# A change to a kernel

A Trainium2 kernel in Tile. Each change is traced through the code before it is run; then its result is given, and at the end why.

## The inputs

From the reference program:

~~~python
D_MODEL = 1024
BATCH = 1
SEQ = 256
DEPTH = 2
N_MIXERS = 2
N_HEADS = 16
HEAD_DIM = D_MODEL // N_HEADS
BLOCK_Q = 128
POOL_WINDOWS = (2, 4, 8, 16)
N_POOL_GROUPS = len(POOL_WINDOWS)
POOL_GROUP = D_MODEL // N_POOL_GROUPS
D_FF = 2816
PLE_DIM = 256
EPS = 1e-6
kernel_name = "hybrid_stickbreak_pool_macaron"
_drawn_inputs = setup_inputs
def setup_inputs(seed: int = 0) -> dict:
    key = jax.random.key(seed)
    ks = iter(jax.random.split(key, 32))
    n_a = (DEPTH + 1) // 2
    n_b = DEPTH // 2
    f32 = jnp.float32
    def w(shape, fan_in):
        return jax.random.normal(next(ks), shape, f32) * fan_in ** -0.5
    def gain(shape):
        return 1.0 + 0.05 * jax.random.normal(next(ks), shape, f32)
    return {
        "x": jax.random.normal(next(ks), (BATCH, SEQ, D_MODEL), f32),
        "p": jax.random.normal(next(ks), (DEPTH, BATCH, SEQ, PLE_DIM), f32),
        "norm_ffn1": gain((DEPTH, D_MODEL)),
        "w_ffn1_gu": w((DEPTH, D_MODEL, 2 * D_FF), D_MODEL),
        "w_ffn1_down": w((DEPTH, D_FF, D_MODEL), D_FF),
        "norm_mix": gain((DEPTH, D_MODEL)),
        "w_qkv": w((n_a, D_MODEL, 3 * D_MODEL), D_MODEL),
        "q_norm": gain((n_a, HEAD_DIM)),
        "k_norm": gain((n_a, HEAD_DIM)),
        "w_o": w((n_a, D_MODEL, D_MODEL), D_MODEL),
        "w_pool_in": w((n_b, D_MODEL, D_MODEL), D_MODEL),
        "w_pool_grp": w((n_b, N_POOL_GROUPS, POOL_GROUP, POOL_GROUP), POOL_GROUP),
        "pool_scale": gain((n_b, D_MODEL)),
        "norm_ffn2": gain((DEPTH, D_MODEL)),
        "w_ffn2_gu": w((DEPTH, D_MODEL, 2 * D_FF), D_MODEL),
        "w_ffn2_down": w((DEPTH, D_FF, D_MODEL), D_FF),
        "norm_ple": gain((DEPTH, D_MODEL)),
        "w_ple_gate": w((DEPTH, D_MODEL, D_MODEL), D_MODEL),
        "w_ple_proj": w((DEPTH, PLE_DIM, D_MODEL), PLE_DIM),
    }
def setup_inputs(seed=0):
    import zlib
    import numpy as np
    out = dict(_drawn_inputs(seed))
    spreads = {}
    factors = {'q_norm': 4.678,
     'k_norm': 5.097,
     'norm_ffn2': 2.755,
     'norm_ple': 24.031,
     'pool_scale': 3.589}
    for name, (base, spread) in spreads.items():
        noise = np.random.default_rng([zlib.crc32(name.encode()), seed]).standard_normal(out[name].shape)
        drawn = base * np.exp(spread * noise) if base else spread * noise
        out[name] = __import__('jax').numpy.asarray(drawn.astype(out[name].dtype))
    for name, factor in factors.items():
        out[name] = (out[name] * factor).astype(out[name].dtype)
    return out
~~~

## The kernel

This version passes the check below. Parts that the changes do not touch are left out, as marked.

~~~python
from contextlib import ExitStack
import numpy as np
import concourse.bacc as bacc
import concourse.bass as bass
import concourse.tile as tile
from concourse import mybir
from concourse._compat import with_exitstack
from concourse.bass_utils import run_bass_kernel_spmd
F32 = mybir.dt.float32
F32R = mybir.dt.float32r
AF = mybir.ActivationFunctionType
ALU = mybir.AluOpType
P = 128
D = 1024
S = 256
DEPTH = 2
NC = D // P
DFF = 2816
NFF = DFF // P
NPAIR = 8
EPS = 1e-6
FIRST = ((0, 1), (1, 2), (2, 4), (4, 6), (6, 8))
MASKED = -float(2.0**100)
UNIT = 16 * P
WINDOWS = (2, 4, 8, 16)
PAD = 16
G_NORM = 0
G_POOL = 64
G_QK = 72
G_COLS = 74
UNITS_FFN = NFF + NFF // 2
UNITS_PLE = 5
# ... lines 33 to 48 stand in the diff
    ("mixer", 0): "ppppapvp",
    ("ffn2", 0): "apppvavv",
    ("ple", 0): "paaaaaaa",
    ("ffn1", 1): "ppvvpppv",
# ... lines 53 to 70 stand in the diff
    PSUM = bass.MemoryType.PSUM
    const = ctx.enter_context(tc.tile_pool(name="const", bufs=1))
    wpool = ctx.enter_context(tc.tile_pool(name="wpool", bufs=3))
# ... lines 74 to 80 stand in the diff
        return f"{s}_{uid[0]}"
    def bank(tag):
        return psum.tile([P, 512], F32, tag=tag, bufs=bufs_of[tag], name=name(tag))
# ... lines 84 to 90 stand in the diff
        return ap.bitcast(F32)
    def dup(ap):
        return ap.unsqueeze(1).to_broadcast([P, 2, S])
    raw, split = {}, {}
    def load(u):
        if u >= UNITS or u in raw:
            return
        t = wpool.tile([P, UNIT], F32, tag="raw", name=name("raw"))
        if u == 0:
            for a, b in FIRST:
                lo, hi = (G_COLS if a else 0) + a * S, G_COLS + b * S
                nc.sync.dma_start(gx[:, lo:hi], gxT[:, lo:hi])
                c = slice(a * UNIT // 8, b * UNIT // 8)
# ... lines 104 to 109 left out
        raw[u] = t
    def divide(u, only=None):
# ... lines 112 to 116 left out
                wpool.tile([P, UNIT], F32R, tag="wh", name=name("wh")),
                wpool.tile([P, UNIT], F32R, tag="wl", name=name("wl")),
            )
        h, lo = split[u]
        pieces, on_dve, on_pool = SPLIT.get(u, (2, 0, 0))
        cuts = [(i * UNIT // pieces, (i + 1) * UNIT // pieces) for i in range(pieces)]
        if u == 0:
            cuts = [(a * UNIT // 8, b * UNIT // 8) for a, b in FIRST]
        for i, (a, b) in enumerate(cuts):
# ... lines 126 to 132 left out
            eng = nc.gpsimd if i >= len(cuts) - on_pool else nc.vector
            eng.tensor_sub(lo[:, c], raw[u][:, c], f(h[:, c]))
    newest = [0]
    def unit(u):
        newest[0] = u
        for v in range(u, u + 4):
            load(v)
        divide(u)
        divide(u + 1)
        return split[u]
    def ahead():
        divide(newest[0] + 2)
    def tile_of(u0, i):
        h, lo = unit(u0 + i // 16)
        c = slice((i % 16) * P, (i % 16 + 1) * P)
        return h[:, c], lo[:, c]
    def mm3(out, w, x, start, stop):
        (wh, wl), (xh, xl) = w, x
        mm(out, wh, xh, start, False)
        mm(out, wh, xl, False, False)
        mm(out, wl, xh, False, stop)
    means = const.tile([P, S], F32R, name="means")
    meanw = means[:, :P]
    nc.vector.memset(f(means), 1.0 / D)
    gx = act.tile([P, G_COLS + NC * S], F32, name="gx")
    g = gx[:, :G_COLS]
    x = gx[:, G_COLS:].rearrange("p (c s) -> p c s", c=NC)
# ... lines 160 to 175 stand in the diff
    band = const.tile([P, 4, P + PAD + P], F32R, name="band")
    band_low = const.tile([P, 4, PAD], F32R, name="band_low")
    def mixer_constants():
        def build(dst, fills):
            t = tmp.tile([P, P + PAD], F32, tag="cb", bufs=1, name=name("cb"))[:, :P]
            nc.gpsimd.memset(t, fills[0])
            for pat, op, fill in fills[1:]:
# ... lines 183 to 186 left out
            for d in dst:
                nc.gpsimd.tensor_copy(d, t)
        build([ident], [1.0, (-1, ALU.is_ge, 0.0), (1, ALU.is_ge, 0.0)])
# ... lines 190 to 217 left out
    acc = r = None
    def begin_norm():
        nonlocal xx, xh, xl, acc
        xx = act.tile([P, 2, NC, S], F32R, tag="xx", bufs=2, name=name("xx"))
        xh, xl = xx[:, 0], xx[:, 1]
        acc = tmp.tile([P, S], F32, tag="acc", name=name("acc"))
    def norm_chunk(which, layer, d, first, pooled=False, squares=True, sqs=None):
# ... lines 225 to 230 left out
        if first:
            nc.gpsimd.tensor_mul(acc, x[:, d], x[:, d])
        elif squares:
            last = d == (1 if pooled else NC - 1)
            on = SQUARE[sqs][d] if sqs is not None else "p"
            tag = "sq" + on
            sq = tmp.tile([P, S], F32, tag=tag, bufs=1, name=name("sq"))
            if on == "a":
                nc.scalar.activation(sq, x[:, d], AF.Square)
            else:
                (nc.gpsimd if on == "p" else nc.vector).tensor_mul(sq, x[:, d], x[:, d])
            (nc.vector if last else nc.gpsimd).tensor_add(acc, acc, sq)
    def rsqrt_newton(y, v, bias, w, tag):
        t = tmp.tile([P, w], F32, tag=tag + "t", name=name("t"))
        nc.vector.tensor_mul(t, y, y)
# ... lines 246 to 252 stand in the diff
        al = tmp.tile([P, S], F32R, tag="al", bufs=1, name=name("al"))
        with tc.high_priority():
            last = nc.scalar.activation(ah, acc, AF.Copy)
# ... lines 256 to 264 stand in the diff
                tables = nc.scalar.preload_act_table_set("natural_log_exp_and_others")
            with tc.issue_after(tables.ins):
# ... lines 267 to 284 stand in the diff
        two = isinstance(out, list)
        for i in halves:
            dst = out[i][:, :S] if two else out[:, i * S : (i + 1) * S]
            for k in order:
                mm3(
# ... lines 290 to 299 stand in the diff
            self.banks = [next_bank(), next_bank()]
        def step(self, n=NC):
            for k in self.order[self.done :][:n]:
# ... lines 303 to 308 stand in the diff
            opening = opening or Opening(u0, (xh, xl), list(range(NC)))
            opening.step()
            statistics()
        with tc.tile_pool(name=name("ffn"), bufs=1) as pool:
            hx = pool.tile([P, 2, NFF, S], F32R, name=name("hx"))
            hh, hl = hx[:, 0], hx[:, 1]
            def gated(j, ps):
                s = tmp.tile([P, S], F32, tag="s", name=name("s"))
# ... lines 317 to 319 left out
                nc.scalar.activation(hh[:, j], s, AF.Copy)
                nc.vector.tensor_sub(hl[:, j], s, f(hh[:, j]))
            waiting = list(enumerate(opening.banks)) if n else []
# ... lines 323 to 325 left out
            for j in range(opened, NFF):
# ... lines 327 to 336 left out
                waiting.append((j, ps))
# ... lines 338 to 344 left out
                ahead()
                if j == 4 and aside is not None:
# ... lines 347 to 349 left out
            for d in range(NC):
                ps = next_bank()
                for k in range(NFF):
                    w = tile_of(u0 + NFF, d * NFF + k)
                    mm3(ps[:, :S], w, (hh[:, k], hl[:, k]), k == 0, k == NFF - 1)
                t = tmp.tile([P, S], F32, tag="s", name=name("s"))
                with tc.high_priority():
                    nc.vector.scalar_tensor_tensor(
                        out=t, in0=ps[:, :S], scalar=0.5, in1=r_ffn, op0=ALU.mult, op1=ALU.mult
                    )
# ... lines 360 to 460 stand in the diff
                    ks = slice(kt * P, kt * P + P)
                    z = z.rearrange("p (a b) -> p a b", a=2)[:, :, : keys[1]]
                    mm(z, kh[:, ks], q[:, :, kt * P :], True, False)
                    mm(z, kh[:, ks], ql[:, :, kt * P :], False, False)
# ... lines 465 to 484 stand in the diff
                for part in (sph, spl):
                    mm(za[:, :, P:], neg, pair(part, late_keys), False, False)
# ... lines 487 to 598 stand in the diff
        with tc.tile_pool(name=name("pool"), bufs=1) as pool:
# ... lines 600 to 623 stand in the diff
                    c = slice((2 * gi + half) * P, (2 * gi + half + 1) * P)
                    o = half * S
                    first = ps[:, o : o + P + PAD]
                    mm(first, uh[:, 0, c], band[:, gi, : P + PAD], half == 0, False)
                    mm(first, ul[:, 0, c], band[:, gi, : P + PAD], False, False)
                    mm(ps[:, o : o + PAD], uh[:, 0, c], band_low[:, gi], False, False)
                    mm(ps[:, o + P : o + S], uh[:, 1, c], band[:, gi, P + PAD :], False, False)
                    mm(
                        ps[:, o + P : o + S], ul[:, 1, c], band[:, gi, P + PAD :], False, half == 1
                    )
                h = pool.tile([P, 2, S], F32R, tag="ph", bufs=4, name=name("ph"))
                lo = pool.tile([P, 2, S], F32R, tag="pl", bufs=4, name=name("pl"))
                v = ps.rearrange("p (a b) -> p a b", a=2)
                with tc.high_priority():
                    nc.scalar.activation(h, v, AF.Copy)
                    nc.vector.tensor_sub(lo, v, f(h))
                parts[gi] = (h, lo)
            def group(gi):
                ps = next_bank()
                wh, wl = unit(ug)
                h, lo = parts[gi]
                for half in range(2):
                    for k in range(2):
                        c0 = (gi * 2 + k) * S + half * P
                        c = slice(c0, c0 + P)
                        mm3(
                            ps[:, half * S : (half + 1) * S], (wh[:, c], wl[:, c]),
                            (h[:, k], lo[:, k]), k == 0, k == 1,
                        )
                for half in range(2):
                    d = 2 * gi + half
                    with tc.high_priority():
                        nc.vector.scalar_tensor_tensor(
                            out=x[:, d], in0=ps[:, half * S : (half + 1) * S],
                            scalar=g[:, G_POOL + d : G_POOL + d + 1], in1=x[:, d],
                            op0=ALU.mult, op1=ALU.add,
                        )
# ... lines 661 to 679 stand in the diff
            opening.step(1)
            group(1)
            opening.step(1)
            group(0)
        return ug + 1, opening
    eh = el = None
    def load_embedding(layer):
        nonlocal eh, el
        p = wpool.tile([P, 2, S], F32, tag="raw", name=name("p"))
        nc.sync.dma_start(p, pT[:, layer])
        eh = act.tile([P, 2, S], F32R, tag="eh", name=name("eh"))
        el = act.tile([P, 2, S], F32R, tag="el", name=name("el"))
        nc.scalar.activation(eh, p, AF.Copy)
# ... lines 693 to 702 stand in the diff
                        c = slice(c0, c0 + P)
                        mm3(
                            ps[:, half * S : (half + 1) * S], (wh[:, c], wl[:, c]),
                            (eh[:, k], el[:, k]), k == 0, k == 1,
                        )
                nc.scalar.activation(
                    proj[:, 2 * i : 2 * i + 2].rearrange("p a b -> p (a b)"), ps, AF.Copy
                )
        return proj, some
    def embed(u0, proj, after):
        xs = (xh, xl)
        opening = Opening(u0, xs, list(range(NC)))
        first = opening.banks
        opening.step(5)
        statistics()
# ... lines 718 to 720 left out
        half = S // 2
        for i in range(4):
# ... lines 723 to 727 left out
            parts = [(0, 2, 0, S)]
            if after is None and i == 3:
                parts = [(0, 1, 0, S), (1, 1, 0, half), (1, 1, half, S)]
# ... lines 731 to 748 left out
    with tc.manual_schedule(engines={mybir.EngineType.PE, mybir.EngineType.SP}):
# ... lines 750 to 755 left out
        for layer in range(DEPTH):
            def rest_of_squares():
                for d in range(4, NC):
                    sq = tmp.tile([P, S], F32, tag="sqv", bufs=1, name=name("sq"))
                    nc.vector.tensor_mul(sq, x[:, d], x[:, d])
                    nc.vector.tensor_add(acc, acc, sq)
            def aside():
                loaded = load_embedding(layer)
                with tc.issue_after(loaded.ins):
                    if layer == 0:
                        mixer_constants()
                    else:
                        pool_constants()
            def norm_after(which, layer, part):
                return lambda d, first: norm_chunk(which, layer, d, first, sqs=part)
            u = ffn(
# ... lines 772 to 784 stand in the diff
                u = ffn(
                    2 * layer + 1, u, norm_after(3, layer, ("ffn2", layer)), opening=opening
                )
                if layer + 1 < DEPTH:
                    u = embed(u, proj, norm_after(0, layer + 1, ("ple", layer)))
                else:
                    u = embed(u, proj, None)
        assert u == UNITS
def _tiles(w):
    k, m = w.shape
    return w.reshape(k // P, P, m // P, P).transpose(2, 1, 0, 3)
def _pairs(w, order=None):
    t = _tiles(w)
    if order is not None:
        t = t[order]
    n = t.shape[0] // 2
    return t.reshape(n, 2, P, -1).transpose(0, 2, 1, 3).reshape(n, P, UNIT)
def _stream(tiles):
    flat = tiles.transpose(1, 0, 2).reshape(P, -1, UNIT)
    return flat.transpose(1, 0, 2)
def _embed_unit(w):
    return w.reshape(2, P, D).transpose(1, 0, 2).reshape(1, P, UNIT)
def _by_chunk(unit):
    return unit.reshape(1, P, 2, NC, P).transpose(0, 1, 3, 2, 4).reshape(1, P, UNIT)
def _ffn_units(gu, down):
    order = [t + half * NFF for t in range(NFF) for half in range(2)]
    return [_pairs(gu, order), _stream(_tiles(down).reshape(NC, P, -1))]
def _weights(a):
    parts = []
    for i in range(DEPTH):
        parts += _ffn_units(a["w_ffn1_gu"][i], a["w_ffn1_down"][i])
        if i == 0:
# ... lines 817 to 829 stand in the diff
            parts.append(w.transpose(3, 0, 2, 1, 4).reshape(4, P, UNIT))
            w = a["w_pool_grp"][i // 2]
            parts.append(w.reshape(4, 2, P, S).transpose(2, 0, 1, 3).reshape(1, P, UNIT))
        parts += _ffn_units(a["w_ffn2_gu"][i], a["w_ffn2_down"][i])
        parts.append(_pairs(a["w_ple_gate"][i]))
    return np.ascontiguousarray(np.concatenate(parts, axis=0))
def _gains(a):
    cols = []
    for n in ("norm_ffn1", "norm_mix", "norm_ffn2", "norm_ple"):
        which = ("norm_ffn1", "norm_mix", "norm_ffn2", "norm_ple").index(n)
        assert which * DEPTH * NC == len(cols)
        order = a[n].reshape(DEPTH * NC, P)
        cols += [order[i] for i in range(DEPTH * NC)]
    cols += list(a["pool_scale"][0].reshape(NC, P))
    for n in ("q_norm", "k_norm"):
        cols.append(np.concatenate([a[n][0], a[n][0]]))
    return np.ascontiguousarray(np.stack(cols, axis=1))
# ... lines 847 to 867 left out
~~~

## The check

Each version is built for the chip and then run in the instruction-level simulator with its race detector on. The run must end, and the outputs must be finite and agree with the reference within bounds. A version can fail by a data race, a semaphore race, a deadlock, NaN or inf, wrong values, a read of memory that it has not written, or a refusal by the build. The simulator fills memory that was never written with NaN and refuses most reads of bytes that still belong to an earlier tile. Tile gives a tile its slot at its first write; tiles of one tag take their slots in the order in which the code first writes them, while other ready work may be reordered; a deadlock over slots is found when the kernel is built. The race detector takes semaphore waits and drains, with what follows from them, as order. Queue order serves between TensorE's matmuls and transposes, except in the row-tile case below; on another engine it does not order a compute instruction's write after an earlier compute instruction's read, whatever the distance. It also counts as data races, when nothing orders them, two engines on one PSUM bank and 32-partition quadrant, reads included; two matmuls from different row tiles of one tiling mode into one bank and quadrant; and two Pool instructions in which different Q7 cores both read or both write the same 16 partitions, the cores being counted from each operand's start partition. A wait on an engine's compute instruction covers its earlier compute instructions. Most reads of SBUF or PSUM bytes last written under another tensor's name are refused, padding included.

## Change 1, to the kernel above

~~~diff
--- before.py
+++ after.py
@@ -33,16 +33,16 @@
 UNITS = (2 * UNITS_FFN + UNITS_PLE) * DEPTH + 16 + 5
 SPLIT = {
     0: (4, 0, 0), 1: (4, 0, 4), 2: (4, 1, 0), 3: (4, 2, 1), 30: (4, 0, 3), 31: (2, 0, 1),
-    32: (2, 0, 2), 34: (4, 0, 4), 35: (4, 0, 4), 36: (2, 0, 1), 37: (4, 1, 2), 38: (2, 0, 2),
-    41: (4, 0, 4), 42: (4, 0, 3), 43: (4, 0, 3), 44: (4, 0, 4), 45: (4, 0, 3), 46: (4, 0, 3),
-    47: (4, 0, 4), 48: (4, 1, 3), 49: (4, 0, 0), 50: (4, 0, 0), 51: (4, 0, 0), 52: (4, 0, 1),
-    53: (4, 0, 4), 55: (4, 0, 4), 80: (4, 0, 0), 81: (4, 1, 3), 82: (4, 0, 4), 83: (4, 1, 0),
-    84: (4, 1, 0), 85: (4, 0, 0), 86: (4, 0, 0), 87: (4, 0, 0), 88: (4, 0, 0), 89: (4, 0, 0),
-    90: (4, 0, 0), 91: (4, 0, 0), 117: (2, 0, 1), 119: (2, 0, 1), 120: (4, 0, 1),
-    121: (4, 0, 0), 122: (4, 0, 0), 123: (4, 0, 0), 124: (4, 0, 0), 125: (4, 0, 0),
-    126: (4, 0, 0), 127: (4, 0, 0), 129: (4, 0, 0), 130: (4, 0, 0), 131: (4, 0, 0),
-    156: (4, 0, 0), 157: (2, 0, 1), 158: (2, 0, 1), 159: (2, 0, 1), 160: (4, 1, 2),
-    161: (4, 0, 4), 162: (4, 0, 4),
+    32: (2, 0, 2), 33: (4, 0, 0), 34: (4, 0, 0), 35: (4, 0, 0), 36: (4, 0, 0), 37: (4, 0, 0),
+    38: (4, 0, 0), 39: (4, 0, 0), 40: (4, 0, 0), 41: (4, 0, 0), 42: (4, 0, 0), 43: (4, 0, 0),
+    44: (4, 0, 0), 45: (4, 0, 0), 46: (4, 0, 0), 47: (4, 0, 0), 48: (4, 0, 0), 49: (4, 0, 0),
+    50: (4, 0, 0), 51: (4, 0, 0), 52: (4, 0, 0), 53: (4, 0, 0), 55: (4, 0, 0), 80: (4, 0, 0),
+    81: (4, 1, 3), 82: (4, 0, 4), 83: (4, 1, 0), 84: (4, 1, 0), 85: (4, 0, 0), 86: (4, 0, 0),
+    87: (4, 0, 0), 88: (4, 0, 0), 89: (4, 0, 0), 90: (4, 0, 0), 91: (4, 0, 0), 117: (2, 0, 1),
+    119: (2, 0, 1), 120: (4, 0, 1), 121: (4, 0, 0), 122: (4, 0, 0), 123: (4, 0, 0),
+    124: (4, 0, 0), 125: (4, 0, 0), 126: (4, 0, 0), 127: (4, 0, 0), 129: (4, 0, 0),
+    130: (4, 0, 0), 131: (4, 0, 0), 156: (4, 0, 0), 157: (2, 0, 1), 158: (2, 0, 1),
+    159: (2, 0, 1), 160: (4, 1, 2), 161: (4, 0, 4), 162: (4, 0, 4),
 }
 SQUARE = {
     ("ffn1", 0): "aavvavpv",
@@ -53,18 +53,12 @@
     ("mixer", 1): "aaaaaapa",
     ("ffn2", 1): "ppppapvv",
 }
-SP_HIGH = ("vv", "vv", "vv", "vv", "vv", "vv", "aa", "va")
-SP_LOW = ("pv", "pp", "pp", "pp", "pp", "pp", "ps", "pv")
-W_HIGH = ("vv", "vv", "vv", "vv", "vv", "vv", "vv", "av")
-W_LOW = ("ps", "ps", "pv", "pv", "ps", "ps", "ps", "pv")
-SQ_LOW = "vppvvvvv"
-K_LOW = "pvvvppvv"
-URGENT = ("exp", "o", "pw", "qk", "sp")
-ITER = "G Q0 N A S C Q1 X"
-DRAIN = (
-    "W00 W03 G4 W02 N S5 C6 W01 W04 W10 W11 W12 W13 G5 "
-    "S6 C7 W20 W21 G6 W14 W05 S7 W25 W06 W15 G7 W16 W23 W24"
-)
+HEADS = """
+q00 q01 q02 q03 q04 q05 N q06 q07 k00 k01 k02 k03 k04 k05 k06 k07
+v00 v01 v02 v03 T0 v04 v05 C0 v06 v07 q10 q11 S0 T1 q12 q13 C1 G0 q14 q15 q16 q17
+S1 T2 k10 k11 C2 G1 k12 k13 k14 k15 S2 T3 k16 k17 C3 G2 v10 v11 v12 v13 S3 T4 v14 v15 C4 G3
+v16 v17 E0 E1 S4 T5 W0 E2 C5 G4 E3 W1 S5 T6 W2 C6 G5 W3 W4 S6 T7 W5 C7 G6 W6 S7 G7 W7
+"""
 @with_exitstack
 def trunk(ctx: ExitStack, tc: tile.TileContext, gxT, pT, wts, outT):
     nc = tc.nc
@@ -74,7 +68,7 @@
     act = ctx.enter_context(tc.tile_pool(name="act", bufs=1))
     tmp = ctx.enter_context(tc.tile_pool(name="tmp", bufs=2))
     psum = ctx.enter_context(tc.tile_pool(name="psum", bufs=1, space=PSUM))
-    bufs_of = {"mm": 3, "z": 3, "st": 1, "o": 1}
+    bufs_of = {"mm": 4, "z": 2, "st": 1, "o": 1}
     uid = [0]
     def name(s):
         uid[0] += 1
@@ -84,7 +78,7 @@
     turn = [0]
     def next_bank():
         turn[0] += 1
-        return bank("z" if turn[0] % 2 else "mm")
+        return bank("z" if turn[0] % 3 == 1 else "mm")
     def mm(out, lhsT, rhs, start, stop):
         nc.tensor.matmul(out, lhsT, rhs, start=start, stop=stop, skip_group_check=True)
     def f(ap):
@@ -160,16 +154,13 @@
     load(0)
     meanc = const.tile([P, 1], F32, name="meanc")
     nc.vector.memset(meanc, 1.0 / D)
-    blkw = const.tile([P, P], F32R, name="blkw")
-    nc.gpsimd.memset(f(blkw), 0.0)
-    for i in range(2):
-        nc.gpsimd.memset(f(blkw[64 * i : 64 * i + 64, 64 * i : 64 * i + 64]), 1.0 / 64)
     warm = bank("o")
     for _ in range(18):
         mm(warm[:, :S], meanw, means, True, True)
     eps = const.tile([P, 1], F32, name="eps")
     nc.gpsimd.memset(eps, EPS)
     ident = const.tile([P, P], F32R, name="ident")
+    identity = f(ident)
     tri = const.tile([P, P], F32R, name="tri")
     neg = const.tile([P, P], F32R, name="neg")
     mask = const.tile([P, 2, P], F32R, name="mask")
@@ -246,7 +237,7 @@
         nc.vector.scalar_tensor_tensor(out=t, in0=v, scalar=bias, in1=t, op0=ALU.add, op1=ALU.mult)
         nc.vector.tensor_scalar(out=t, in0=t, scalar1=-0.5, scalar2=1.5, op0=ALU.mult, op1=ALU.add)
         nc.vector.tensor_mul(y, y, t)
-    def statistics(columns=False):
+    def statistics():
         nonlocal r
         st = bank("st")
         ah = tmp.tile([P, S], F32R, tag="ah", bufs=1, name=name("ah"))
@@ -256,9 +247,6 @@
             nc.vector.tensor_sub(al, acc, f(ah))
         mm(st[:, :S], meanw, ah, True, False)
         mm(st[:, :S], meanw, al, False, True)
-        if columns:
-            for t in range(2):
-                mm(st[:, S + t : S + t + 1], acc[:, t * P : (t + 1) * P], meanc, True, True)
         r = tmp.tile([P, S], F32, tag="r", name=name("r"))
         with tc.high_priority():
             with tc.issue_after(last.ins):
@@ -267,18 +255,6 @@
                 nc.scalar.activation(r, st[:, :S], AF.Ln, bias=eps)
             nc.scalar.activation(r, r, AF.Exp, scale=-0.5)
             rsqrt_newton(r, st[:, :S], EPS, S, "r")
-        if not columns:
-            return None
-        ms = st[:, S : S + 2]
-        rc = tmp.tile([P, 2], F32, tag="rc", bufs=1, name="rc")
-        nc.scalar.activation(rc, ms, AF.Ln, bias=eps)
-        nc.scalar.activation(rc, rc, AF.Exp, scale=-0.5)
-        rsqrt_newton(rc, ms, EPS, 2, "rc")
-        epsms = tmp.tile([P, S], F32, tag="epsms", bufs=1, name="epsms")
-        nc.vector.tensor_scalar(
-            out=epsms, in0=st[:, :S], scalar1=EPS, scalar2=EPS, op0=ALU.add, op1=ALU.mult
-        )
-        return rc, epsms
     def project(u, out, src, order=range(NC), halves=(0, 1), start=None, stop=None):
         start = order[0] if start is None else start
         stop = order[-1] if stop is None else stop
@@ -290,10 +266,6 @@
                     dst, tile_of(u, i * 8 + k), (src[0][:, k], src[1][:, k]),
                     (two or i == 0) and k == start, k == stop,
                 )
-    def project_late(u, out, src, order, late):
-        a, b = order[: NC - late], order[NC - late :]
-        project(u, out, src, a, start=order[0], stop=order[-1])
-        project(u, out, src, b, start=order[0], stop=order[-1])
     class Opening:
         def __init__(self, u0, src, order):
             self.us, self.src, self.order, self.done = (u0, u0 + 1), src, order, 0
@@ -303,6 +275,38 @@
                 for u, out in zip(self.us, self.banks):
                     project(u, out, self.src, (k,), start=self.order[0], stop=self.order[-1])
                 self.done += 1
+    def project_tokens(u0, ps, chunks):
+        for k in chunks:
+            wh, wl = unit(u0 + k // 4)
+            w = slice(k % 4 * 512, k % 4 * 512 + 512)
+            for t in range(2):
+                c = slice(t * P, (t + 1) * P)
+                mm(ps[t], xh[:, k, c], wh[:, w], k == 0, False)
+                mm(ps[t], xh[:, k, c], wl[:, w], False, False)
+                mm(ps[t], xl[:, k, c], wh[:, w], False, k == NC - 1)
+    def token_scales():
+        st = bank("st")
+        for t in range(2):
+            mm(st[:, t : t + 1], acc[:, t * P : (t + 1) * P], meanc, True, True)
+        rc = tmp.tile([P, 2], F32, tag="rc", bufs=1, name=name("rc"))
+        epsms = tmp.tile([P, 2], F32, tag="epsms", bufs=1, name=name("epsms"))
+        with tc.high_priority():
+            nc.scalar.activation(rc, st[:, :2], AF.Ln, bias=eps)
+            nc.scalar.activation(rc, rc, AF.Exp, scale=-0.5)
+            nc.vector.tensor_scalar(
+                out=epsms, in0=st[:, :2], scalar1=EPS, scalar2=EPS, op0=ALU.add, op1=ALU.mult
+            )
+            rsqrt_newton(rc, st[:, :2], EPS, 2, "rc")
+        return rc, epsms
+    def keep_tokens(high, low, ps, rc):
+        with tc.high_priority():
+            for t in range(2):
+                scale = rc[:, t : t + 1]
+                nc.scalar.activation(high[:, t], ps[t], AF.Copy, scale=scale)
+                nc.vector.scalar_tensor_tensor(
+                    out=low[:, t], in0=ps[t], scalar=scale, in1=f(high[:, t]),
+                    op0=ALU.mult, op1=ALU.subtract,
+                )
     def ffn(n, u0, last_norm, aside=None, before=None, opening=None):
         opened = 2 if n else 0
         if n:
@@ -360,101 +364,83 @@
                     nc.vector.tensor_add(x[:, d], x[:, d], t)
                     last_norm(d, d == 0)
         return u0 + UNITS_FFN
-    def attention(u0, layer):
-        uqk = [u0, u0 + 1] + [u0 + j for j in range(6, 12)]
-        uv, uo = u0 + 2, u0 + 12
+    def attention(u0, layer, embedding):
+        ue, uo = u0 + 12, u0 + 13
         with tc.tile_pool(name=name("attn"), bufs=1) as pool:
             v = act.tile([P, 2, 2, D], F32R, tag="xx", bufs=2, name="v")
             vh, vl = v[:, 0], v[:, 1]
             oh = pool.tile([P, NC, S], F32R, name="oh")
             ol = pool.tile([P, NC, S], F32R, name="ol")
-            gq = tmp.tile([P, 1], F32, tag="gq", bufs=1, name="gq")
-            nc.vector.tensor_scalar_mul(gq, g[:, G_QK : G_QK + 1], 0.125)
-            gk = g[:, G_QK + 1 : G_QK + 2]
+            gk = tmp.tile([P, 1], F32, tag="gk", bufs=1, name="gk")
+            nc.vector.tensor_scalar_mul(gk, g[:, G_QK : G_QK + 1], 0.125)
+            nc.vector.tensor_mul(gk, gk, g[:, G_QK + 1 : G_QK + 2])
             late_keys, all_keys = (slice(0, S), P), (slice(S, S + 512), S)
             def pair(t, keys):
                 c, n = keys
                 return t[:, c].rearrange("p (a b) -> p a b", b=n)
-            def urgent(what):
-                return tc.high_priority() if what in URGENT else ExitStack()
-            def copy(engine, out, v):
-                if engine == "a":
-                    nc.scalar.activation(out, v, AF.Copy)
-                else:
-                    nc.vector.tensor_copy(out, v)
-            def low(engine, out, v, h, c):
-                mid = (c.start + c.stop) // 2
-                cuts = [c] if engine in "pv" else [slice(c.start, mid), slice(mid, c.stop)]
-                for i, c in enumerate(cuts):
-                    eng = nc.gpsimd if engine == "p" or engine == "s" and i else nc.vector
-                    eng.tensor_sub(out[:, c], v[:, c], f(h[:, c]))
-            sph, spl, wh_, wl_ = (
-                pool.tile([P, S + 512], F32R, name=n) for n in ("sph", "spl", "pwh", "pwl")
+            sph, spl, wh_, wl_, sp, w = (
+                pool.tile([P, S + 512], F32R if n[-1] in "hl" else F32, name=n)
+                for n in ("sph", "spl", "pwh", "pwl", "spv", "pwv")
             )
-            qk, zs = {}, {}
             blocks = []
             for i in range(2):
                 t = [pool.tile([P, 2, S], F32R, name=f"{n}{i}") for n in ("qh", "ql")]
-                for v in t:
-                    nc.gpsimd.memset(f(v[64:, 0]), 0.0)
-                    nc.gpsimd.memset(f(v[:64, 1]), 0.0)
+                for q in t:
+                    nc.gpsimd.memset(f(q[64:, 0]), 0.0)
+                    nc.gpsimd.memset(f(q[:64, 1]), 0.0)
                 blocks.append(t)
-            def heads_qk(j, ps=None, halves=(0, 1)):
-                ps = bank("mm") if ps is None else ps
-                if j == 0:
-                    project_late(uqk[j], ps, (xh, xl), list(range(NC)), 1)
-                else:
-                    project(uqk[j], ps, (xh, xl), halves=halves)
-                return ps
-            def square_qk(j, ps):
-                sq = pool.tile([P, 512], F32, tag="qksq", name=name("qksq"))
-                h = pool.tile([P, 512], F32R, tag="sqh", name=name("sqh"))
-                lo = pool.tile([P, 512], F32R, tag="sql", name=name("sql"))
-                with urgent("sq"):
-                    nc.scalar.activation(h, ps, AF.Square)
-                    nc.scalar.activation(sq, ps, AF.Square)
-                    low(SQ_LOW[j], lo, sq, h, slice(0, 512))
-                return h, lo
-            def norm_qk(j, ps, sq):
-                ms = bank("st")
-                mm(ms, blkw, sq[0], True, False)
-                mm(ms, blkw, sq[1], False, True)
-                v = pool.tile([P, 512], F32, tag="qkv", name=name("qkv"))
-                nc.vector.tensor_add(
-                    v.rearrange("p (a b) -> p a b", a=2), ms.rearrange("p (a b) -> p a b", a=2),
-                    dup(epsms),
-                )
-                y = pool.tile([P, 512], F32, tag="qky", name=name("qky"))
-                nc.scalar.activation(y, v, AF.Ln)
-                nc.scalar.activation(y, y, AF.Exp, scale=-0.5)
-                t = pool.tile([P, 512], F32, tag="qkt", name=name("qkt"))
-                nc.vector.tensor_mul(t, y, y)
-                nc.vector.scalar_tensor_tensor(
-                    out=t, in0=t, scalar=-0.5, in1=v, op0=ALU.mult, op1=ALU.mult
-                )
-                nc.vector.scalar_tensor_tensor(
-                    out=y, in0=t, scalar=1.5, in1=y, op0=ALU.add, op1=ALU.mult
-                )
-                for i, gain in enumerate((gq, gk)):
-                    c = slice(i * S, (i + 1) * S)
-                    nc.vector.scalar_tensor_tensor(
-                        out=y[:, c], in0=ps[:, c], scalar=gain, in1=y[:, c],
-                        op0=ALU.mult, op1=ALU.mult,
-                    )
+            normed, qk, zs, ob = {}, {}, {}, []
+            def normalize(what, ps, epsms):
+                ms = pool.tile([P, 2, 8], F32, tag="ms", name=name("ms"))
+                rs = pool.tile([P, 2, 8], F32, tag="rs", name=name("rs"))
+                y = pool.tile([P, 2, 512], F32, tag="y", bufs=3, name=name("y"))
+                with tc.high_priority():
+                    for t in range(2):
+                        sq = pool.tile([P, 8, 64], F32, tag="qksq", name=name("qksq"))
+                        nc.scalar.activation(
+                            sq, ps[t].rearrange("p (a b) -> p a b", a=8), AF.Square
+                        )
+                        nc.vector.reduce_sum(out=ms[:, t], in_=sq, axis=mybir.AxisListType.X)
+                        nc.vector.tensor_scalar(
+                            out=ms[:, t], in0=ms[:, t], scalar1=1.0 / 64,
+                            scalar2=epsms[:, t : t + 1], op0=ALU.mult, op1=ALU.add,
+                        )
+                    m, r_ = (a.rearrange("p a b -> p (a b)") for a in (ms, rs))
+                    nc.scalar.activation(r_, m, AF.Ln)
+                    nc.scalar.activation(r_, r_, AF.Exp, scale=-0.5)
+                    rsqrt_newton(r_, m, 0.0, 16, "rs")
+                    for t in range(2):
+                        nc.vector.tensor_mul(
+                            y[:, t].rearrange("p (a b) -> p a b", a=8),
+                            ps[t].rearrange("p (a b) -> p a b", a=8),
+                            rs[:, t].unsqueeze(2).to_broadcast([P, 8, 64]),
+                        )
+                normed[what] = y
+            def transpose(j):
+                st = bank("st")
+                c = slice(j % 4 * P, j % 4 * P + P)
+                for i, what in enumerate("qk"):
+                    for t in range(2):
+                        o = (2 * i + t) * P
+                        nc.tensor.transpose(
+                            st[:, o : o + P], normed[what, j // 4][:, t, c], identity
+                        )
                 q, ql = blocks[j % 2]
                 kh = pool.tile([P, S], F32R, tag="kh", bufs=2, name=name("kh"))
                 kl = pool.tile([P, S], F32R, tag="kl", bufs=2, name=name("kl"))
-                with urgent("qk"):
-                    nc.scalar.activation(kh, y[:, S:], AF.Copy)
-                    (nc.gpsimd if K_LOW[j] == "p" else nc.vector).tensor_sub(kl, y[:, S:], f(kh))
+                with tc.high_priority():
+                    nc.scalar.activation(kh, st[:, S:], AF.Copy, scale=gk)
+                    nc.vector.scalar_tensor_tensor(
+                        out=kl, in0=st[:, S:], scalar=gk, in1=f(kh),
+                        op0=ALU.mult, op1=ALU.subtract,
+                    )
                     for a in range(2):
                         b = slice(64 * a, 64 * a + 64)
-                        nc.scalar.activation(q[b, a], y[b, :S], AF.Copy)
-                        nc.vector.tensor_sub(ql[b, a], y[b, :S], f(q[b, a]))
+                        nc.scalar.activation(q[b, a], st[b, :S], AF.Copy)
+                        nc.vector.tensor_sub(ql[b, a], st[b, :S], f(q[b, a]))
                 qk[j] = (q, ql, kh, kl)
             def scores(j):
                 q, ql, kh, kl = qk.pop(j)
-                sp = pool.tile([P, S + 512], F32, tag="sp", name=name("sp"))
                 zs[j] = []
                 for kt, keys in ((1, late_keys), (0, all_keys)):
                     z = bank("z")
@@ -465,20 +451,18 @@
                     mm(z, kl[:, ks], q[:, :, kt * P :], False, False)
                     mm(z[:, :, :P], ident, mask, False, True)
                     zs[j].append((z, keys))
-                    e = pool.tile([P, 2, keys[1]], F32, tag=f"e{kt}", name=name("e"))
-                    with urgent("e"):
+                    e = pair(sp, keys)
+                    c = keys[0]
+                    with tc.high_priority():
                         nc.scalar.activation(e, z, AF.Abs)
                         nc.scalar.activation(e, e, AF.Exp, scale=-1.0)
                         nc.scalar.activation(e, e, AF.Ln, bias=1.0)
-                    with urgent("sp"):
                         nc.vector.scalar_tensor_tensor(
-                            out=pair(sp, keys), in0=z, scalar=0.0, in1=e, op0=ALU.max, op1=ALU.add
+                            out=e, in0=z, scalar=0.0, in1=e, op0=ALU.max, op1=ALU.add
                         )
-                        copy(SP_HIGH[j][1 - kt], sph[:, keys[0]], sp[:, keys[0]])
-                    with urgent("spl"):
-                        low(SP_LOW[j][1 - kt], spl, sp, sph, keys[0])
+                        nc.vector.tensor_copy(sph[:, c], sp[:, c])
+                        nc.vector.tensor_sub(spl[:, c], sp[:, c], f(sph[:, c]))
             def stick(j):
-                w = pool.tile([P, S + 512], F32, tag="w", name=name("w"))
                 (zl, _), (za, _) = zs[j]
                 for part in (sph, spl):
                     mm(zl, tri, pair(part, late_keys), False, part is spl)
@@ -487,112 +471,64 @@
                 for part in (sph, spl):
                     mm(za, tri, pair(part, all_keys), False, part is spl)
                 for z, keys in zs.pop(j):
-                    with urgent("exp"):
+                    c = keys[0]
+                    with tc.high_priority():
                         nc.scalar.activation(pair(w, keys), z, AF.Exp)
-                    c = keys[0]
-                    with urgent("pw"):
-                        copy(W_HIGH[j][0 if keys is late_keys else 1], wh_[:, c], w[:, c])
-                        low(W_LOW[j][0 if keys is late_keys else 1], wl_, w, wh_, c)
+                        nc.vector.tensor_copy(wh_[:, c], w[:, c])
+                        nc.vector.tensor_sub(wl_[:, c], w[:, c], f(wh_[:, c]))
             def gather(j):
                 o = bank("o")
                 c = slice(j * P, (j + 1) * P)
                 o3 = o.rearrange("p (a b) -> p a b", a=2)
-                for t, keys in ((0, all_keys), (1, late_keys)):
+                for t, keys in ((1, late_keys), (0, all_keys)):
                     dst = o3[:, :, t * P :]
-                    mm(dst, vh[:, t, c], pair(wh_, keys), t == 0, False)
+                    mm(dst, vh[:, t, c], pair(wh_, keys), t == 1, False)
                     mm(dst, vh[:, t, c], pair(wl_, keys), False, False)
-                    mm(dst, vl[:, t, c], pair(wh_, keys), False, t == 1)
+                    mm(dst, vl[:, t, c], pair(wh_, keys), False, t == 0)
                 for a in range(2):
                     rows = slice(64 * a, 64 * a + 64)
                     src = o[rows, a * S : (a + 1) * S]
-                    with urgent("o"):
+                    with tc.high_priority():
                         nc.scalar.activation(oh[rows, j], src, AF.Copy)
                         nc.vector.tensor_sub(ol[rows, j], src, f(oh[rows, j]))
-            def values_product(k, vb):
-                wh, wl = unit(uv + k // 2)
-                for t in range(2):
-                    c = slice(t * P, (t + 1) * P)
-                    for half in range(2):
-                        w = slice((k % 2) * D + half * 512, (k % 2) * D + half * 512 + 512)
-                        mm(vb[t][half], xh[:, k, c], wh[:, w], k == 0, False)
-                        mm(vb[t][half], xh[:, k, c], wl[:, w], False, False)
-                        mm(vb[t][half], xl[:, k, c], wh[:, w], False, k == NC - 1)
-            ps = heads_qk(0)
-            rc, epsms = statistics(columns=True)
-            sq = square_qk(0, ps)
-            ps1 = heads_qk(1)
-            vb = [[bank("z"), bank("z")], [bank("z"), bank("o")]]
-            for k in range(NC):
-                values_product(k, vb)
-                if k == 1:
-                    norm_qk(0, ps, sq)
-                    sq = square_qk(1, ps1)
-            for t in range(2):
-                for half in range(2):
-                    c = slice(half * 512, half * 512 + 512)
-                    nc.scalar.activation(vh[:, t, c], vb[t][half], AF.Copy, scale=rc[:, t : t + 1])
-                    nc.vector.scalar_tensor_tensor(
-                        out=vl[:, t, c], in0=vb[t][half], scalar=rc[:, t : t + 1],
-                        in1=f(vh[:, t, c]), op0=ALU.mult, op1=ALU.subtract,
+            def w_o(k):
+                wh, wl = unit(uo + k // 2)
+                if k == 0:
+                    ob.extend(bank("mm") for _ in range(4))
+                for m in range(NC):
+                    c = slice((k % 2) * D + m * P, (k % 2) * D + (m + 1) * P)
+                    mm3(
+                        ob[m // 2][:, (m % 2) * S : (m % 2 + 1) * S], (wh[:, c], wl[:, c]),
+                        (oh[:, k], ol[:, k]), k == 0 and m % 2 == 0, k == NC - 1,
                     )
-            ahead()
-            ps = ps1
-            for j in range(2, NPAIR):
-                nxt = bank("mm")
-                for step in ITER.split():
-                    if step[0] == "Q":
-                        heads_qk(j, nxt, (int(step[1]),))
-                    elif step == "G" and j >= 4:
-                        gather(j - 4)
-                    elif step == "S" and j >= 3:
-                        stick(j - 3)
-                    elif step == "N":
-                        norm_qk(j - 1, ps, sq)
-                    elif step == "C":
-                        scores(j - 2)
-                    elif step == "X":
-                        sq_next = square_qk(j, nxt)
-                    elif step == "A":
-                        ahead()
-                ps, sq = nxt, sq_next
-            src = (oh, ol)
-            ob = {}
-            def w_o(u, *order):
-                if u not in ob:
-                    ob[u] = bank("mm")
-                project(uo + u, ob[u], src, order, start=0, stop=7)
-            done = {0: [], 1: [], 2: []}
-            for step in DRAIN.split():
-                n = [int(c) for c in step[1:]]
-                if step[0] == "W":
-                    w_o(*n)
-                    done[n[0]].append(n[1])
-                elif step[0] == "N":
-                    norm_qk(NPAIR - 1, ps, sq)
+            banks, rc, epsms = [], None, None
+            for step in HEADS.split():
+                what, n = step[0], step[1:]
+                if what in "qkv":
+                    group = "qkv".index(what) + 3 * int(n[0])
+                    k = int(n[1])
+                    if k == 0:
+                        banks = [bank("mm"), bank("mm")]
+                    project_tokens(u0 + 2 * group, banks, (k,))
+                    if k == NC - 1 and what == "v":
+                        c = slice(int(n[0]) * 512, int(n[0]) * 512 + 512)
+                        keep_tokens(vh[:, :, c], vl[:, :, c], banks, rc)
+                    elif k == NC - 1:
+                        normalize((what, int(n[0])), banks, epsms)
+                elif what == "N":
+                    rc, epsms = token_scales()
+                elif what == "E":
+                    embedding(int(n), tag="st")
                 else:
-                    {"G": gather, "S": stick, "C": scores}[step[0]](*n)
+                    {"T": transpose, "C": scores, "S": stick, "G": gather, "W": w_o}[what](int(n))
             begin_norm()
-            def residual(u, halves):
-                for d, ps in zip((2 * u, 2 * u + 1), halves):
-                    nc.vector.tensor_add(x[:, d], x[:, d], ps)
+            for d in range(NC):
+                with tc.high_priority():
+                    nc.vector.tensor_add(
+                        x[:, d], x[:, d], ob[d // 2][:, (d % 2) * S : (d % 2 + 1) * S]
+                    )
                     norm_chunk(2, layer, d, d == 0, sqs=("mixer", 0))
-            for u in range(3):
-                w_o(u, *[k for k in range(NC) if k not in done[u]])
-                residual(u, (ob[u][:, :S], ob[u][:, S:]))
-            last = [bank("z"), bank("z")]
-            project(uo + 3, last, src)
-            residual(3, [t[:, :S] for t in last])
-        return u0 + 16
-    def token_scales():
-        st = bank("st")
-        for t in range(2):
-            mm(st[:, t : t + 1], acc[:, t * P : (t + 1) * P], meanc, True, True)
-        rc = tmp.tile([P, 2], F32, tag="rc", bufs=1, name=name("rc"))
-        with tc.high_priority():
-            nc.scalar.activation(rc, st[:, :2], AF.Ln, bias=eps)
-            nc.scalar.activation(rc, rc, AF.Exp, scale=-0.5)
-            rsqrt_newton(rc, st[:, :2], EPS, 2, "rc")
-        return rc
+        return u0 + 17
     def pooling(u0, layer, embedding):
         u0, ug = u0 + 1, u0 + 5
         order = [6, 7, 4, 5, 2, 3, 0, 1]
@@ -600,24 +536,6 @@
             uh = pool.tile([P, 2, D], F32R, name="uh")
             ul = pool.tile([P, 2, D], F32R, name="ul")
             parts = {}
-            def values(half, ps, chunks):
-                for k in chunks:
-                    wh, wl = unit(u0 + 2 * (1 - half) + k // 4)
-                    w = slice(k % 4 * 512, k % 4 * 512 + 512)
-                    for t in range(2):
-                        c = slice(t * P, (t + 1) * P)
-                        mm(ps[t], xh[:, k, c], wh[:, w], k == 0, False)
-                        mm(ps[t], xh[:, k, c], wl[:, w], False, False)
-                        mm(ps[t], xl[:, k, c], wh[:, w], False, k == NC - 1)
-            def keep(half, ps, rc):
-                c = slice(half * 512, half * 512 + 512)
-                with tc.high_priority():
-                    for t in range(2):
-                        nc.scalar.activation(uh[:, t, c], ps[t], AF.Copy, scale=rc[:, t : t + 1])
-                        nc.vector.scalar_tensor_tensor(
-                            out=ul[:, t, c], in0=ps[t], scalar=rc[:, t : t + 1],
-                            in1=f(uh[:, t, c]), op0=ALU.mult, op1=ALU.subtract,
-                        )
             def pool_window(gi):
                 ps = next_bank()
                 for half in range(2):
@@ -661,19 +579,20 @@
                         norm_chunk(2, layer, d, d == 6, pooled=True, sqs=("mixer", 1))
             embedding(0, 1, 2, 3)
             a = [next_bank(), next_bank()]
-            values(1, a, range(5))
-            rc = token_scales()
-            values(1, a, range(5, NC))
-            keep(1, a, rc)
+            project_tokens(u0 + 0, a, range(5))
+            rc, _ = token_scales()
+            project_tokens(u0 + 0, a, range(5, NC))
+            keep_tokens(uh[:, :, 512:], ul[:, :, 512:], a, rc)
             b = [next_bank(), next_bank()]
-            values(0, b, range(2))
+            project_tokens(u0 + 2, b, range(2))
             pool_window(3)
             pool_window(2)
-            values(0, b, range(2, NC))
-            keep(0, b, rc)
+            project_tokens(u0 + 2, b, range(2, NC))
+            keep_tokens(uh[:, :, :512], ul[:, :, :512], b, rc)
             begin_norm()
             group(3)
             group(2)
+            ahead()
             pool_window(1)
             pool_window(0)
             opening = Opening(ug + 1, (xh, xl), order)
@@ -693,10 +612,10 @@
         return nc.gpsimd.tensor_sub(el, p, f(eh))
     def embedding_of(u0, pool):
         proj = pool.tile([P, NC, S], F32, name=name("proj"))
-        def some(*which):
+        def some(*which, tag=None):
             for i in which:
                 wh, wl = unit(u0)
-                ps = next_bank()
+                ps = bank(tag) if tag else next_bank()
                 for half in range(2):
                     for k in range(2):
                         c0 = k * D + (2 * i + half) * P
@@ -772,13 +691,10 @@
                 2 * layer, u, norm_after(1, layer, ("ffn1", layer)), aside,
                 None if layer else rest_of_squares,
             )
-            if layer == 0:
-                u = attention(u, layer)
             with tc.tile_pool(name=name("embed"), bufs=1) as pool:
                 if layer == 0:
-                    proj, embedding = embedding_of(u, pool)
-                    embedding(0, 1, 2, 3)
-                    u, opening = u + 1, None
+                    proj, embedding = embedding_of(u + 12, pool)
+                    u, opening = attention(u, layer, embedding), None
                 else:
                     proj, embedding = embedding_of(u, pool)
                     u, opening = pooling(u, layer, embedding)
@@ -817,13 +733,11 @@
             parts[:1] = [_by_chunk(parts[0][:1]), parts[0][1:]]
         if i % 2 == 0:
             w = a["w_qkv"][i // 2]
-            order = [t + half * NC for t in range(NC) for half in range(2)]
-            qk = _pairs(w[:, : 2 * D], order)
-            parts.append(qk[:2])
-            parts.append(w[:, 2 * D :].reshape(4, 2, P, D).transpose(0, 2, 1, 3).reshape(4, P, UNIT))
-            parts.append(qk[2:])
-            parts.append(_pairs(a["w_o"][i // 2]))
+            w = w.reshape(2, 4, P, 3, 2, 512).transpose(4, 3, 0, 2, 1, 5)
+            parts.append(w.reshape(12, P, UNIT))
             parts.append(_embed_unit(a["w_ple_proj"][i]))
+            w = a["w_o"][i // 2].reshape(4, 2, P, D)
+            parts.append(w.transpose(0, 2, 1, 3).reshape(4, P, UNIT))
         else:
             parts.append(_embed_unit(a["w_ple_proj"][i]))
             w = a["w_pool_in"][i // 2].reshape(2, 4, P, 2, 512)[:, :, :, ::-1]
~~~

### Trace

1. The hunks, in the diff's order.
- `SPLIT`: units 33 to 53 and unit 55 become `(4, 0, 0)`. This only moves the engine of the weight splits.
- `SP_HIGH`, `ITER`, `DRAIN` and their kin go; the `HEADS` schedule arrives.
- `bufs_of` becomes mm 4, z 2, st 1, o 1; `next_bank` takes z one turn in three.
- `blkw` goes; `identity = f(ident)` arrives.
- `statistics` loses `columns`. `project_tokens`, `token_scales` and `keep_tokens` become shared.
- `attention` is rewritten: token-major q, k and v, `normalize`, `transpose`, shared `sp` and `w`, reversed `gather`, and new `w_o`.
- `pooling` calls the shared helpers and adds `ahead()`.
- `some` gains `tag`. The embed pool now encloses attention. `_weights` is reordered.

2. PSUM. 4 + 2 + 1 + 1 = 8 banks of 2 KiB, which is all there are. `turn[0] % 3 == 1` gives z, mm, mm, so any six consecutive turns take two z and four mm. The old rotation took three and three, so the depth of six is kept.

3. Weight layout. `w.reshape(2, 4, P, 3, 2, 512).transpose(4, 3, 0, 2, 1, 5)` gives [half, which, k//4, P, k%4, 512], so a unit is 2·group + k//4 with group = which + 3·half. The reader uses `group = "qkv".index(what) + 3 * int(n[0])` and `unit(u0 + k // 4)` with columns `k % 4 * 512`. They agree. The embed unit is 12 and w_o is 13 to 16, with (k%2)·D + m·P inside a unit, as `w_o` reads it. Total 17 against the old 16 + 1, so `assert u == UNITS` stands.

4. Weight slots (wh and wl, three each). Units 0 to 11 run in order. Does E2 after W0 read a lost slot? E0 divides 12 and 13; W0 divides 14, which takes the slot of 11, last read by v17. E2 and E3 read 12, still held. Unit 15 is divided first at W2, after E3. Unit 16 comes at W4, after W1, the last reader of 13. Closed by the order "W0 E2 C5 G4 E3 W1 S5 T6 W2". The raw loads go to u+3, whose slot is that of u, already divided at the preceding unit.

5. The mm banks in attention. q0 takes two and k0 two; v0 needs q0's pair, freed by `normalize` at q07. That call needs `epsms`, set at N after q05, so the name exists. N's matmuls read `acc` and `meanc`, both written earlier. W0 takes all four banks after `keep_tokens` of v17, whose two sources are then read out. E uses st, so it does not ask for a fifth mm bank. No cycle appears.

6. The y tiles: three slots for q0, k0, q1 and k1. k1 is written at k17 and needs q0's slot, last read by T3. `HEADS` has "S2 T3 k16 k17 C3", so T3 precedes on TensorE. T4 follows k17, so `normed["k", 1]` exists. Closed.

7. Single buffers. C(j) writes `sp`, `sph` and `spl`; S(j) reads the latter two and writes `w` and `wh_`; G(j) reads `wh_`. The string gives C0 S0 C1 G0 S1 C2 G1 and at the end "C7 G6 W6 S7 G7 W7". Every S(j) precedes C(j+1) and every G(j) precedes S(j+1). C(j+1) takes two z banks after S(j)'s exponentials read the former pair. `blocks[j % 2]` and `kh` with two slots: T2 follows C0, and T7 follows C5. st alternates between T and E, each evacuated by its own copies.

8. `normalize`. With raw q, mean + EPS·(ms + EPS) is the quantity whose inverse root gives the normed head; `epsms` is (ms + EPS)·EPS per token, and `scalar1=1.0 / 64` forms the mean over 64 columns. All 16 values of `ms` are written before Ln. `tensor_mul` has one PSUM input. The gains q·k·0.125 go on k alone; the score is a sum over the dimension of the products, so it is equal.

9. `transpose`. In and out are fp32. `ident` is filled by `mixer_constants`, called from layer 0's `aside`, before T0, and read under the same tensor by a bitcast. The four transposes fill columns 0 to 511; a flag that clears bits leaves data, as the Trainium skill's PSUM page states. The output has the input's dtype. Rows 64a of pair j are head 2j+a, as `q[b, a]` expects; the other halves are zeroed by `memset`.

10. `gather`, reversed. t=1 starts and writes columns 128 to 255 of each half. Does t=0 without start add to stale data in columns 0 to 127? The Trainium skill (PSUM) says the first flag clears bits over the whole 2 KiB bank and a clear bit means overwrite. So those columns are overwritten and the others summed. `w_o` with `m % 2 == 0` rests on the same rule, m even being issued first.

11. The xx tag: `v` takes the slot of the ffn1 input; `begin_norm` comes after all steps, so its tile waits only for projections already issued. W7 needs `oh[:, 7]` from G7, and W5 follows G5. Residual adds read `ob[d // 2]` halves after k = 7.

12. `ahead()` in pooling: `newest` is ug, so ug+2 is divided in the slot of ug-1, last read by `project_tokens(u0 + 2, b, range(2, NC))`. The raw tile is loaded by `unit(ug - 1)`. `values(1)` read u0 and `values(0)` u0+2; the new calls match.

13. SBUF, in bytes, from printed tiles. const 8256; wpool 9 × 8192 = 73728; act 8512 + 32768 + 4096 = 45376; tmp about 14176. Attention: oh and ol 16384, six of 3072 = 18432, blocks 8192, kh and kl 4096, y 12288, qksq 2048, ms and rs 128, in all 61568. The enclosing embed pool adds 8192. Sum 211296, against about 208 KiB = 212992 in the Trainium skill's SBUF page. The margin is about 1.7 KB.

14. That sum lacks whatever `embed` takes in left-out lines 723 to 748; a further tmp tag of 2 KiB would exceed the limit. Printed lines do not show one. The old version's peak was about 205376 by the same count, so the growth is about 6 KB. The shared `sp` as `e`, a single `w` and three y slots all save space. The question stays open, but no printed line overflows.

15. Weighing. Values, bank order and slot order close on the printed lines. The riskiest new access is k1's y write into q0's slot, closed by T3 standing before k17. The remaining doubt is the space of step 13, a build refusal if hidden tags are large. The forecast is a pass, with a refusal for space as the alternative.

Verdict before the run: it passes the check (chance of passing: 70 in 100).

### Result

The version passed the check. It also gave the right result on a Trainium2 chip.

## Why change 1 passed

A near version deadlocked:

~~~text
DeadlockException: Deadlock detected!
Tile z_309_3167 (needed by I-3168, InstMatmult from kernel.py::83) is waiting for a slot of tag 'z' of pool 'psum' (bufs=2); all of that tag's slots are held by z_303_3106, z_304_3117.
Tile wh_330_3372 (needed by I-3374, InstActivation from kernel.py::126) is waiting for a slot of tag 'wh' of pool 'wpool' (bufs=3); all of that tag's slots are held by wh_301_3084, wh_307_3157, wh_315_3222.
Tile raw_335_3463 (needed by I-3464, InstDMACopy from kernel.py::103) is waiting for a slot of tag 'raw' of pool 'wpool' (bufs=3); all of that tag's slots are held by raw_306_3155, raw_314_3220, raw_329_3370.
[cut]
~~~

From that version to this one:

~~~diff
--- before.py
+++ after.py
@@ -519,5 +519,5 @@
                     rc, epsms = token_scales()
                 elif what == "E":
-                    embedding(int(n))
+                    embedding(int(n), tag="st")
                 else:
                     {"T": transpose, "C": scores, "S": stick, "G": gather, "W": w_o}[what](int(n))
@@ -613,8 +613,8 @@
     def embedding_of(u0, pool):
         proj = pool.tile([P, NC, S], F32, name=name("proj"))
-        def some(*which):
+        def some(*which, tag=None):
             for i in which:
                 wh, wl = unit(u0)
-                ps = next_bank()
+                ps = bank(tag) if tag else next_bank()
                 for half in range(2):
                     for k in range(2):
~~~

The change survives at E0. `HEADS` runs C4 before E0 and S4 after it; `scores` takes both z banks, and `zs[j]` keeps them until `stick(j)`, which needs later TensorE instructions. PE stands in `tc.manual_schedule`, so its order is fixed. With `bufs_of` at z 2, no projection between C4 and S4 may ask for z.

`embedding(int(n), tag="st")` and `ps = bank(tag) if tag else next_bank()` keep it off z. The st bank is released by copies that need nothing later: `transpose`'s copies, or the activation into `proj`.

The near version calls `next_bank()`. The message has `z_309_3167` waiting while `z_303_3106` and `z_304_3117` hold both slots. The message does not name E0, but the counter fits: C4 takes 303 and 304, G3's o bank 305, `unit(u0)` raw 306, wh 307 and wl 308, then ps 309. So the holders are likely pair 4, released only by S4 behind the blocked matmul. The wh and raw waits are likely its consequence. The rule comes from the message and the code's slot counts.

After W0, `ob` holds all four mm banks until the residual adds, so an E2 or E3 sent to mm would likely block too (not run).

The trace in hindsight. The outcome was right, but step 5 closed E only by "does not ask for a fifth mm bank"; the z pair held from C4 to S4 across E0 was not tested, though the near version failed there. Step 1's "only moves the engine" is false: units 33, 36, 38, 39 and 40 also go from two pieces to four. Step 4's "E0 divides 12 and 13" is false: v14's `unit` already divided 12 through `divide(u + 1)`, so E0 adds 13. Step 7's "st alternates between T and E" is false: no T stands between E0 and E1 or between E2 and E3. Step 14's "all save space" is false: y takes 12288 bytes against 6144 for qkv, qky and qkt, and `w` was already single; only `e` inside `sp` saves, 3072. The pass settles the space doubt of steps 13 and 14, which rested on left-out lines.

To carry over. When work is moved into a fixed TensorE schedule, list the PSUM slots held open at each insertion point, and check that its bank tag can be released without an instruction that stands later in that order.
